# A change to a kernel

A Trainium2 kernel in Tile. Each change is traced through the code before it is run; then its result is given, and at the end why.

## The inputs

From the reference program:

~~~python
D_MODEL = 1024
BATCH = 1
SEQ = 128
DEPTH = 2
DEC_BATCH = 1
DEC_SEQ = 512
PAST_LEN = 256
GRID_W = 64
Q_BLOCK = 128
EPS = 1e-6
ROPE_BASE = 10000.0
MLA_HEADS = 8
MLA_Q_RANK = 256
MLA_KV_RANK = 128
MLA_NOPE = 64
MLA_ROPE = 32
MLA_V = 64
MLA_QK = MLA_NOPE + MLA_ROPE
RET_HEADS = 4
RET_DK = 64
RET_DV = 128
RET_CHUNK = 64
DIFF_HEADS = 4
DIFF_DH = 64
DIFF_W = DIFF_HEADS * 2 * DIFF_DH
RWKV_HEADS = 8
RWKV_HS = 64
RWKV_W = RWKV_HEADS * RWKV_HS
RWKV_W_LORA = 64
RWKV_A_LORA = 64
RWKV_G_LORA = 128
D_FF = 2816
EVEN_SIZES = (MLA_Q_RANK, MLA_KV_RANK, MLA_ROPE, RET_HEADS * RET_DK, RET_HEADS * RET_DK, RET_HEADS * RET_DV, RET_HEADS * RET_DV)
EVEN_IN = sum(EVEN_SIZES)
RWKV_SIZES = (RWKV_W, RWKV_W, RWKV_W, RWKV_W_LORA, RWKV_W_LORA, RWKV_A_LORA, RWKV_A_LORA, RWKV_G_LORA)
RWKV_IN = sum(RWKV_SIZES)
ODD_SIZES = (DIFF_W, DIFF_W, DIFF_W, RWKV_IN)
ODD_IN = sum(ODD_SIZES)
kernel_name = 'hybrid_diffusion_prefix_trunk_step'
~~~

The reference program's inputs, by name, type and shape:

~~~text
x_prompt: float32 [1, 128, 1024]
x_sample: float32 [1, 512, 1024]
cache_mla_ckv: float32 [1, 1, 256, 128]
cache_mla_krope: float32 [1, 1, 256, 32]
state_ret: float32 [1, 1, 2, 4, 64, 128]
cache_diff_k: float32 [1, 1, 256, 4, 2, 64]
cache_diff_v: float32 [1, 1, 256, 4, 128]
state_rwkv: float32 [1, 1, 2, 8, 64, 64]
c: float32 [1, 1024]
c_ctx: float32 [1024]
ada_w: float32 [2, 1024, 6144]
ada_b: float32 [2, 6144]
norm_mix_g: float32 [2, 1024]
norm_ffn_g: float32 [2, 1024]
w_out: float32 [2, 1024, 1024]
ffn_up: float32 [2, 1024, 5632]
ffn_conv_w: float32 [2, 3, 5632]
ffn_conv_b: float32 [2, 5632]
ffn_down: float32 [2, 2816, 1024]
a_w_in: float32 [1, 1024, 1952]
mla_q_norm: float32 [1, 256]
mla_kv_norm: float32 [1, 128]
mla_w_uq: float32 [1, 256, 768]
mla_w_ukv: float32 [1, 128, 1024]
mla_qn: float32 [1, 96]
mla_kn: float32 [1, 96]
ret_decay: float32 [1, 2, 4]
ret_gn: float32 [1, 512]
b_w_in: float32 [1, 1024, 3456]
diff_qn: float32 [1, 64]
diff_kn: float32 [1, 64]
diff_lam: float32 [1, 4, 64]
diff_gn: float32 [1, 512]
rwkv_mu: float32 [1, 1920]
rwkv_w0: float32 [1, 2, 512]
rwkv_w_up: float32 [1, 2, 64, 512]
rwkv_a0: float32 [1, 2, 512]
rwkv_a_up: float32 [1, 2, 64, 512]
rwkv_g_up: float32 [1, 128, 512]
rwkv_k_k: float32 [1, 512]
rwkv_k_a: float32 [1, 512]
rwkv_r_k: float32 [1, 8, 64]
rwkv_gn: float32 [1, 512]
~~~

## The kernel

This version passes the check below. Parts that the changes do not touch are left out, as marked.

~~~python
import math
from contextlib import ExitStack, contextmanager
import numpy as np
import concourse.bass as bass
import concourse.tile as tile
from concourse import mybir
F32 = mybir.dt.float32
F32R = mybir.dt.float32r
I32 = mybir.dt.int32
AF = mybir.ActivationFunctionType
OP = mybir.AluOpType
AX = mybir.AxisListType
PSUM = bass.MemoryType.PSUM
D = 1024
LAT, CTX, TOK, PAST = 512, 128, 640, 256
FF = 2816
NFT = FF // 128
EPS = 1e-6
# ... lines 19 to 25 stand in the diff
    ("cw0", 132), ("cw1", 132), ("cb0", 44), ("cb1", 44), ("qnorm", 2), ("kvnorm", 1),
    ("qn", 1), ("kn", 1), ("qn1", 1), ("kn1", 1), ("retgn", 4), ("diffgn", 4),
    ("mu", 15), ("kk", 4), ("ka", 4), ("rk", 4), ("rgn", 4), ("a0", 8),
]
_ROW = [("qnr", 32), ("knr", 32), ("dqn", 64), ("dkn", 64), ("decay", 8), ("lam", 256)]
_CST = [("cosm", 128), ("sinm", 128), ("reta", 128), ("retb", 128),
        ("qpf", 128), ("qpb", 128), ("kpf", 1), ("kpb", 1)]
_CST2 = [("tri0", 130), ("tri1", 130), ("mask", 128), ("blk2", 2)]
_CST3 = [("st64", 32), ("st128", 32), ("sel", 512)]
def _offs(spec):
    d, o = {}, 0
    for n, w in spec:
        d[n] = (o, w)
        o += w
    return d, o
VOFF, VLEN = _offs(_VEC)
# ... lines 42 to 45 left out
def _rope_tables(rot):
    n = rot // 4
    t = np.arange(LAT)
# ... lines 49 to 85 left out
def _consts3():
    out = np.zeros((128, C3LEN), np.float32)
    st = out[:, C3OFF["st64"][0]:]
    st[:64, 0] = 1.0
    st[64:, 1] = 1.0
    st[:, 32:34] = 1.0 / 128
# ... lines 92 to 96 left out
def _fm(v):
    return np.asarray(v).reshape(-1, 128).T
def _layout(x):
# ... lines 100 to 102 left out
    o["xT"] = np.ascontiguousarray(xs.T.reshape(8, 128, TOK))
# ... lines 104 to 137 left out
    o["ident"] = np.eye(128, dtype=np.float32)
# ... lines 139 to 146 left out
    cq, ckv, kr, rq, rk, rv, rg = np.split(wa, np.cumsum([256, 128, 32, 256, 256, 512]), axis=1)
    o["wa_fm"] = fm_w(np.concatenate([cq, ckv, rq, rk, rg], 1))
    o["wa_tm"] = tm_w(np.concatenate([rv, kr], 1), 272)
    o["w_uq"] = a["mla_w_uq"][0].reshape(2, 128, 768)
    o["w_ukv"] = np.ascontiguousarray(a["mla_w_ukv"][0].reshape(128, 8, 2, 64).transpose(0, 2, 1, 3)).reshape(128, 1024)
    o["ckvT"] = np.ascontiguousarray(a["cache_mla_ckv"][0, 0].T)
# ... lines 153 to 166 left out
    for l in range(2):
        o[f"w_out{l}"] = fm_w(a["w_out"][l])
        o[f"up{l}"] = fm_w(a["ffn_up"][l])
# ... lines 170 to 173 left out
NSTEP = {"dense": 64, "mla_proj": 35, "mla_attn": 61, "retention": 30, "ada_side": 18, "pre": 36, "lb": 32, "lc": 5, "steps": 13}
# ... lines 175 to 178 left out
class Side:
    def __init__(self, gen, tc):
        self.gen, self.tc, self.acc, self.marks = gen, tc, 0.0, [None] * (LAG + 1)
# ... lines 182 to 186 left out
    def step(self):
# ... lines 188 to 190 left out
        if m is not None:
# ... lines 192 to 195 left out
def weave(bg, rate, *parts):
    ev = []
    for i, (g, b, e) in enumerate(parts):
# ... lines 199 to 202 left out
    for _, i in ev:
        n0 = len(bg.traced()) if bg is not None else 0
        next(parts[i][0], None)
        if bg is not None:
            bg.mark(n0)
            bg.acc += rate / len(ev)
            while bg.acc >= 1:
                bg.acc -= 1
                bg.step()
    for g, _, _ in parts:
        for _ in g:
            pass
class Trunk:
    def __init__(self, tc, a, stack):
        self.tc, self.nc, self.a = tc, tc.nc, a
        self.st = stack
        ent = stack.enter_context
        self.cp = ent(tc.tile_pool(name="consts", bufs=1))
        self.sp = ent(tc.tile_pool(name="sp", bufs=6))
        self.dp = ent(tc.tile_pool(name="dram", bufs=2, space=bass.MemoryType.DRAM))
        self.n = 0
        self.jobs, self.cur, self.dma_at, self.split_at = [], 0, 0, 0
        self.raw, self.ready = {}, {}
        self.RA, self.SA = 4, 1
        self.limit = 1 << 30
    def pool(self, name, bufs=1, side="right"):
        return self.tc.tile_pool(name=self.nm(name), bufs=bufs, side=side, reuse_waits="tile")
    def psum(self, name, bufs=1):
# ... lines 231 to 238 stand in the diff
        with self.psum("psp", ps) as self.psp, self.psum("mmp", mm) as self.mmp:
            yield
    def X(self, s):
        return self.xp.tile([128, TOK], F32, name=self.nm(s), tag="x")
    def xload(self, src, eng=None):
        self.x = []
        for k in range(8):
            t = self.xp.tile([128, TOK], F32, name=self.nm("x"), tag="x")
            (eng or self.nc.scalar).dma_start(t, src[k])
            self.x.append(t)
    def spill(self, tiles, tag):
        ds = []
        for i, t in enumerate(tiles):
            d = self.dp.tile([128, TOK], F32, name=self.nm("sp"), tag=f"{tag}{i}")
# ... lines 253 to 255 left out
    @contextmanager
    def tpool(self, n, w=TOK):
        prev = getattr(self, "tp", None)
        with self.pool("tp", n) as p:
            self.tp, pw, self.tw = p, getattr(self, "tw", 0), w
            yield p
        self.tp, self.tw = prev, pw
    def A(self, s="a", dt=F32R, w=TOK):
        t = self.actp.tile([128, TOK], dt, name=self.nm(s), tag="act")
        return t[:, :w]
    def nm(self, s):
        self.n += 1
        return f"{s}{self.n}"
    def T(self, s="t", w=TOK, dt=F32):
        t = self.tp.tile([128, self.tw], dt, name=self.nm(s), tag="t")
        return t[:, :w]
    def W(self, s="w", w=1024, dt=F32):
        t = self.wp.tile([128, 1024], dt, name=self.nm(s), tag="w")
        return t[:, :w]
    def S(self, s, w, tag=None):
        return self.sp.tile([128, w], F32, name=self.nm(s), tag=tag or f"s{w}", bufs=12 if w == 1 else 3)
    def MM(self):
        return self.mmp.tile([128, 1024], F32, name=self.nm("mm"), tag="mm")
    def PS(self, s="ps"):
        return self.psp.tile([128, 512], F32, name=self.nm(s), tag="ps")
    def vec(self, n, j=0, w=1):
        o, _ = VOFF[n]
# ... lines 283 to 289 left out
    def setup(self):
# ... lines 291 to 294 left out
        self.ident = self.cp.tile([128, 128], F32, name="ident")
        nc.scalar.dma_start(self.ident, a["ident"])
# ... lines 297 to 299 left out
        for i, v in enumerate((1.0 / D, 1.0 / 256, 1.0 / 128, 1.0 / 64)):
            nc.gpsimd.memset(self.invd[:, i:i + 1], v)
        self.ada = [self.cp.tile([128, 48, 2], F32, name=f"ada{l}") for l in range(2)]
        self.nx = None
# ... lines 304 to 307 left out
        nc.scalar.activation(th, cT, AF.Tanh, scale=0.5)
# ... lines 309 to 311 left out
    def setup_late(self):
        nc, a = self.nc, self.a
        self.rt = self.cp.tile([128, RLEN], F32, name="rt")
        for t, src in ((self.rt, bass.AP(tensor=a["row"].tensor, offset=a["row"].offset, ap=[[0, 128], [1, RLEN]])), (self.ct, a["cst"])):
            i = nc.sync.dma_start(t, src)
# ... lines 317 to 319 left out
        sel = self.W("sel", 512)
        nc.sync.dma_start(sel, a["cst3"][:, 64:])
        nc.gpsimd.tensor_copy(self.sel.rearrange("p a f -> p (a f)"), sel)
    def job(self, kind, ap, shape):
        self.jobs.append((kind, ap, shape))
    def pump(self, upto_split):
        nc = self.nc
        upto_split = min(upto_split, len(self.jobs), self.limit)
        def fetch(upto):
            while self.dma_at < min(upto, len(self.jobs), self.limit):
                kind, ap, n = self.jobs[self.dma_at]
                t = self.W("raw", n)
# ... lines 332 to 334 left out
        fetch(self.split_at + self.RA)
        while self.split_at < upto_split:
            kind, ap, n = self.jobs[self.split_at]
            t = self.raw.pop(self.split_at)
            if kind == "w":
                hi, lo = self.W("hi", n, F32R), self.W("lo", n, F32R)
                nc.scalar.copy(hi, t)
                nc.vector.tensor_tensor(lo, t, hi.bitcast(F32), op=OP.subtract)
# ... lines 343 to 346 left out
            fetch(self.split_at + self.RA)
    def get(self, ahead=None):
        self.pump(self.cur + 1 + (self.SA if ahead is None else ahead))
        r = self.ready.pop(self.cur)
        self.cur += 1
        return r
    def jobs_fm(self, name, m, k0=0, nk=8):
        ap = self.a[name][m]
        self.job("w", ap[:, k0 * 128:(k0 + nk) * 128], nk * 128)
    def split(self, src, w=TOK, hi_eng="act", lo_eng="dve"):
        hi, lo = self.T("hi", w, F32R), self.T("lo", w, F32R)
        self.split_to(hi, lo, src, hi_eng, lo_eng)
        return hi, lo
    def split_to(self, hi, lo, src, hi_eng="act", lo_eng="dve"):
        nc = self.nc
        if hi_eng == "act":
            nc.scalar.copy(hi, src)
        else:
            nc.vector.tensor_copy(hi, src)
        e = nc.vector if lo_eng == "dve" else nc.gpsimd
        e.tensor_tensor(lo, src, hi.bitcast(F32), op=OP.subtract)
    def fm_tile(self, acts, nks, w=TOK):
        g = self.fm_steps(acts, nks, w)
        while True:
            try:
                next(g)
            except StopIteration as e:
                return e.value
    def fm_steps(self, acts, nks, w=TOK):
        nc = self.nc
        ps = self.MM()
# ... lines 378 to 382 left out
        for nk in nks:
            hi, lo = self.get()
            for k in range(nk):
                ah, al = acts[done]
                ws = slice(k * 128, k * 128 + 128)
                first, last = done == 0, done == total - 1
# ... lines 389 to 399 left out
        for _ in range(n):
# ... lines 401 to 404 left out
    def bcast(self, cols, mm=None):
# ... lines 406 to 410 left out
        for t in range(5):
# ... lines 412 to 415 left out
            for i in range(n):
                nc.tensor.matmul(mm[i * m:i * m + m, ts], cols[:, t, i:i + 1].to_broadcast([128, m]), self.ident, start=True, stop=True,
                                 skip_group_check=True)
        return mm[:, :TOK]
    def fm_rstd(self, accs, inv_cols):
        rv = self.fm_rstd_cols(accs, inv_cols)
        return [self.bcast(rv[:, :, i:i + 1]) for i in range(len(accs))]
    def fm_rstd_cols(self, accs, inv_cols):
        nc = self.nc
        na = len(accs)
        ps = self.PS("sum")
        for i, acc in enumerate(accs):
            for t in range(5):
                nc.tensor.matmul(ps[:, t * na + i:t * na + i + 1], acc[:, t * 128:t * 128 + 128],
                                 self.invd[:, inv_cols[i]:inv_cols[i] + 1], start=True, stop=True)
        x = self.S("ms", 5 * na)
        nc.vector.tensor_scalar(x, ps[:, :5 * na], EPS, None, op0=OP.add)
        r = self.rsqrt(x, 5 * na)
        return r.rearrange("p (t n) -> p t n", t=5)
    def sq_add(self, k):
        nc = self.nc
        if k == 0:
            self.acc = self.np_.tile([128, TOK], F32, name=self.nm("acc"), tag="n")
            nc.scalar.activation(self.acc, self.x[0], AF.Square)
        else:
            s = self.np_.tile([128, TOK], F32, name=self.nm("sq"), tag="n")
            nc.scalar.activation(s, self.x[k], AF.Square)
            nc.vector.tensor_tensor(self.acc, self.acc, s, op=OP.add)
# ... lines 444 to 448 left out
    def ada_group(self, l, g):
        nc = self.nc
        ps = self.PS("ada")
        for k in range(8):
            pieces = [self.get(), self.get()]
            for j in range(4):
                nc.tensor.matmul(ps[32 * j:32 * j + 32, :], self.cs[:, k, :], pieces[j // 2][:, (j % 2) * 512:(j % 2) * 512 + 512],
                                 start=k == 0, stop=k == 7, skip_group_check=True)
            yield
        s = self.W("adas", 512)
        nc.scalar.copy(s, ps)
        pt = self.PS("adat")
        for t in range(4):
            nc.tensor.transpose(pt[:, t * 128:t * 128 + 128], s[:, t * 128:t * 128 + 128], self.ident)
        ab = self.vec(f"ab{l}", 16 * g, 16).rearrange("p (j t) -> p j t", t=4)
        nc.vector.tensor_tensor(
            self.ada[l][:, 16 * g:16 * g + 16, :].rearrange("p (j t) c -> p j t c", t=4),
            pt.rearrange("p (t j c) -> p j t c", t=4, c=32)[:, :, :, 0:2],
            ab[:, :, :, None].to_broadcast([128, 4, 4, 2]), op=OP.add)
        yield
    def ada_half(self, c0):
        nc = self.nc
        ps = self.PS("ada")
        for k in range(8):
            p = self.get(0)
            for j in range(2):
                nc.tensor.matmul(ps[32 * j:32 * j + 32, :], self.cs[:, k, :], p[:, j * 512:j * 512 + 512],
                                 start=k == 0, stop=k == 7, skip_group_check=True)
        s = self.W("adas", 512)
        nc.scalar.copy(s[0:64], ps[0:64])
        pt = self.PS("adat")
        for t in range(4):
            nc.tensor.transpose(pt[:, t * 64:t * 64 + 64], s[0:64, t * 128:t * 128 + 128], self.ident[0:64, 0:64])
        ab = self.vec("ab0", c0, 8).rearrange("p (j t) -> p j t", t=4)
        nc.vector.tensor_tensor(
            self.ada[0][:, c0:c0 + 8, :].rearrange("p (j t) c -> p j t c", t=4),
            pt[:, :256].rearrange("p (t j c) -> p j t c", t=4, c=32)[:, :, :, 0:2],
            ab[:, :, :, None].to_broadcast([128, 2, 4, 2]), op=OP.add)
    def ada_v(self, l, part, k, cond):
        return self.ada[l][:, part * 8 + k, cond:cond + 1]
    def norm_am(self, l, which):
        nc = self.nc
        sc = 1 if which == "m" else 4
        g = self.vec(f"ng{which}{l}", 0, 8)
        am = self.sp.tile([128, 8, 2], F32, name=self.nm("am"), tag="am", bufs=2)
        nc.vector.scalar_tensor_tensor(am, self.ada[l][:, sc * 8:sc * 8 + 8, :], 1.0, g[:, :, None].to_broadcast([128, 8, 2]),
                                       op0=OP.add, op1=OP.mult)
        return am
    def norm_mod(self, side):
        nc = self.nc
        (rb,) = self.fm_rstd([self.acc], [0])
        xr = []
        for k in range(8):
            xr.append(self.T("xr"))
            nc.vector.tensor_tensor(xr[k], self.x[k], rb, op=OP.mult)
        self.ada_half(8)
        am = self.norm_am(0, "m")
        for k in range(8):
            for c, s in ((0, slice(0, LAT)), (1, slice(LAT, TOK))):
                nc.vector.tensor_scalar(xr[k][:, s], xr[k][:, s], am[:, k, c:c + 1], None, op0=OP.mult)
# ... lines 509 to 512 left out
        for k in range(8):
            hi, lo = self.A("hi"), self.A("lo")
            for c, s in ((0, slice(0, LAT)), (1, slice(LAT, TOK))):
                sh = self.ada_v(0, 0, k, c)
                nc.scalar.activation(hi[:, s], xr[k][:, s], AF.Identity, bias=sh)
                nc.vector.scalar_tensor_tensor(lo[:, s], xr[k][:, s], sh, hi[:, s].bitcast(F32), op0=OP.add, op1=OP.subtract)
            h.append((hi, lo))
            if k == 0:
                self.pump(self.cur + 1)
        return h
    def norm_begin(self, l, which, pool):
        nc = self.nc
        am = self.norm_am(l, which)
        sh = self.ada[l][:, (0 if which == "m" else 24):, :][:, 0:8, :]
        shh, shl = (self.sp.tile([128, 8, 2], F32R, name=self.nm(n), tag=n, bufs=2) for n in ("shh", "shl"))
        nc.vector.tensor_copy(shh, sh)
        nc.vector.tensor_tensor(shl, sh, shh.bitcast(F32), op=OP.subtract)
        self.nx = (l, am, (shh, shl), pool, [])
    def norm_k(self, k):
        nc = self.nc
        l, am, shs, pool, h = self.nx
        hi, lo = (pool.tile([128, TOK + 2], F32R, name=self.nm(n), tag="h") for n in ("hhi", "hlo"))
        for c, s in ((0, slice(0, LAT)), (1, slice(LAT, TOK))):
            nc.scalar.activation(hi[:, s], self.x[k][:, s], AF.Identity, scale=am[:, k, c:c + 1])
            nc.vector.scalar_tensor_tensor(lo[:, s], self.x[k][:, s], am[:, k, c:c + 1], hi[:, s].bitcast(F32), op0=OP.mult, op1=OP.subtract)
        for t, sh in zip((hi, lo), shs):
            nc.gpsimd.tensor_copy(t[:, TOK:], sh[:, k])
        h.append((hi, lo))
    def norm_end(self, us, rb):
        nc = self.nc
        h = self.nx[-1]
        self.nx = None
        p0 = self.fm_tile(h, [8], TOK + 2)
        rv = self.fm_rstd_cols([self.acc], [0])
        p1 = self.fm_tile(h, [8], TOK + 2)
        for t0, t1 in ((0, 4), (4, 5)):
            ps = self.PS("rb")
            for t in range(t0, t1):
                nc.tensor.transpose(ps[:, (t - t0) * 128:(t - t0) * 128 + 128], rv[:, t].to_broadcast([128, 128]), self.ident)
            nc.scalar.copy(rb[:, t0 * 128:t1 * 128], ps[:, :(t1 - t0) * 128])
        p2 = self.fm_tile(h, [8], TOK + 2)
        self.fm_norm(h, us[0], rb, p0)
        self.fm_norm(h, us[1], rb, p1)
        self.fm_norm(h, us[2], rb, p2)
        return h
    def fm_norm(self, h, u, rb, ps=None):
        nc = self.nc
        if ps is None:
            ps = self.fm_tile(h, [8], TOK + 2)
        sh = self.sp.tile([128, 2], F32, name=self.nm("shv"), tag="shv", bufs=4)
        nc.vector.tensor_copy(sh, ps[:, TOK:])
        for c, (s, o) in enumerate(((slice(0, LAT), slice(1, 513)), (slice(LAT, TOK), slice(515, 643)))):
            nc.vector.tensor_tensor(u[:, o], ps[:, s], rb[:, s], op=OP.mult)
            nc.scalar.activation(u[:, o], u[:, o], AF.Identity, bias=sh[:, c:c + 1])
    def residual(self, l, part, m, ps, first=True, last=True):
        nc = self.nc
        x = self.x[m]
        for c, s in ((0, slice(0, LAT)), (1, slice(LAT, TOK))):
            nc.vector.scalar_tensor_tensor(x[:, s], ps[:, s], self.ada_v(l, part, m, c), x[:, s], op0=OP.mult, op1=OP.add)
        if last:
            self.sq_add(m)
            if self.nx is not None:
                self.norm_k(m)
    def ffn_jobs(self, l, ada=False):
        ks = [0]
        for b in UP_BLOCKS:
            ks.append(ks[-1] + b)
        seq = []
        nb = len(UP_BLOCKS)
        for b in range(nb):
            for i in range(ks[b], ks[b + 1]):
                if b and i == ks[b]:
                    continue
                seq.append(("u", i))
            if b + 1 < nb:
                seq.append(("u", ks[b + 1]))
# ... lines 589 to 630 stand in the diff
                        nc.vector.scalar_tensor_tensor(ac, u[:, 0:642], cv[:, 0, f:f + 1], ac, op0=OP.mult, op1=OP.add)
                        nc.vector.scalar_tensor_tensor(ac, u[:, 2:644], cv[:, 2, f:f + 1], ac, op0=OP.mult, op1=OP.add)
                        halves.append(ac)
                    ga, gb = halves
                    th = self.T("th", 642)
# ... lines 636 to 656 stand in the diff
            self.residual(l, 2, m, ps)
    def head_sums(self, sqs, stat, mmt, tile):
        nc = self.nc
        r = mmt()
        st = self.c3[:, 32 * stat:32 * stat + 32]
        for b, e in ((192, 512), (512, 832)):
            for p in range(4):
                nc.tensor.matmul(r[32 * p:32 * p + 32, b:e], st, sqs[p][:, b - 192:e - 192], start=True, stop=True, skip_group_check=True)
        rows = tile(F32)
        nc.scalar.copy(rows, r[:, 192:832])
        tr = mmt()
        for t in range(5):
            nc.tensor.transpose(tr[:, t * 128:t * 128 + 128], rows[:, t * 128:t * 128 + 128], self.ident)
        x = self.S("ms", 40)
        nc.vector.tensor_scalar(x.rearrange("q (t p i) -> q t p i", t=5, p=4),
                                tr[:, :TOK].rearrange("q (t p j) -> q t p j", t=5, p=4)[:, :, :, 0:2], EPS, None, op0=OP.add)
        return self.rsqrt(x, 40)
    def head_rows(self, r, mmt, tile):
# ... lines 675 to 678 left out
        hi = self.sp.tile([128, 40], F32R, name=self.nm("rh"), tag="rh", bufs=2)
        nc.vector.tensor_copy(hi, r)
        hv, rv = (x.rearrange("q (t p i) -> q t p i", t=5, p=4) for x in (hi.bitcast(F32), r))
        nc.vector.tensor_copy(cv[:, :, :, 0:2], hv)
        nc.vector.tensor_tensor(cv[:, :, :, 2:4], rv, hv, op=OP.subtract)
        tr = mmt()
        for t in range(5):
            nc.tensor.transpose(tr[:, t * 128:t * 128 + 128], c[:, t * 128:t * 128 + 128], self.ident)
        rows = tile(F32R)
        nc.scalar.copy(rows, tr[:, :TOK])
        return (rows,)
    def head_bcast(self, rows, p, mmt):
        mm = mmt()
        for b, e in ((192, 512), (512, 832)):
            for i, r in enumerate(rows):
                self.nc.tensor.matmul(mm[:, b:e], self.sel[:, p], r[:, b - 192:e - 192], start=i == 0, stop=i == len(rows) - 1)
        return mm[:, 192:832]
    def even_jobs(self):
        for m in range(3):
            self.jobs_fm("wa_fm", m)
        for g in range(2):
            for k0, nk in ((0, 3), (3, 3), (6, 2)):
                self.job("w", self.a["wa_tm"][g][:, k0 * 272:(k0 + nk) * 272], nk * 272)
        for k in range(2):
            self.job("w", self.a["w_uq"][k], 768)
        self.job("w", self.a["w_ukv"], 1024)
        for m in range(3, 11):
            self.jobs_fm("wa_fm", m)
    def log1p_tab(self, lg, dec):
# ... lines 708 to 712 left out
        nc.scalar.activation(u, ab, AF.Exp, scale=-1.0)
# ... lines 714 to 723 left out
    def even_mix(self, side):
        nc = self.nc
        dram = lambda n, sh: self.dp.tile(sh, F32, name=n, tag=n)
        D = dict(q=dram("mq", [5, 96, 1024]), k=dram("mk", [7, 96, 1024]), v=dram("mv", [7, 128, 512]), g=dram("rg", [4, 128, TOK]))
        with self.pool("e0") as self.ep, self.tpool(6) as self.ta:
# ... lines 729 to 731 left out
            v = [self.ep.tile([128, 512], F32, name=f"rv{i}") for i in range(5)]
            with self.tpool(4):
                rq, rk = ([self.T(n) for _ in range(2)] for n in ("rq", "rk"))
                with self.tpool(14):
# ... lines 736 to 738 left out
                with self.pool("mp") as mp:
                    self.RA = 1
                    wq = [self.get(0) for _ in range(3)]
                    weave(None, 0, (self.dense(h, rq, rk, D, mp), *W1[:2]), (self.mla_proj(cqn, ccs, kr, wq, D, mp), *W1[2:]))
                    del h, wq, cqn
                    self.RA = 4
                with self.pool("mt", 2) as mp, self.pool("rt", 4) as rp:
                    o = [(self.A("ohi"), self.A("olo")) for _ in range(4)]
                    ro = []
                    weave(None, 0, (self.mla_attn(D, o, mp), *W2[:2]), (self.retention(rq, rk, v, D, ro, rp), *W2[2:4]), (side, *W2[4:]))
            for t in ro:
                hi, lo = self.A("ohi"), self.A("olo")
                self.split_to(hi, lo, t)
                o.append((hi, lo))
        return o
    def dense(self, h, rq, rk, D, mp):
        nc = self.nc
        for m in range(8):
            ps = yield from self.fm_steps(h, [8])
            if m < 2:
                nc.scalar.copy(rq[m], ps)
            elif m < 4:
                nc.scalar.mul(rk[m - 2], ps, 0.125)
            else:
                t = mp.tile([128, TOK], F32, name=self.nm("rg"), tag="rg", bufs=2)
                nc.scalar.activation(t, ps, AF.Tanh, scale=0.5)
# ... lines 765 to 769 left out
    def even_in(self, h, v, kr, side):
        nc, a = self.nc, self.a
        cq = []
        for m in range(3):
            ps = self.fm_tile(h, [8])
            t = self.T("cq")
            nc.scalar.copy(t, ps)
            cq.append(t)
            if m == 0:
                for _ in side:
                    pass
        sq = [self.T("csq") for _ in range(3)]
# ... lines 782 to 784 left out
        for g in range(2):
            ws = [self.get(0) for _ in range(3)]
            for t in range(5):
                ps = self.PS("rv")
                n = 0
                for bi, nk in enumerate((3, 3, 2)):
                    hi, lo = ws[bi]
                    for k in range(nk):
                        ah, al = h[bi * 3 + k]
# ... lines 794 to 827 left out
        hi, lo = self.get(0)
# ... lines 829 to 862 left out
    def mla_proj(self, cqn, ccs, kr, wq, D, mp):
# ... lines 864 to 886 left out
        for tt in range(5):
# ... lines 888 to 891 left out
            for g in range(2):
                n = 0
                for k in range(2):
                    hi, lo = wq[k]
                    ah, al = cqn[k]
# ... lines 897 to 905 left out
            src = cqn[2]
# ... lines 907 to 939 left out
    def softmax_p(self, sc, n, scale, tag="mx"):
# ... lines 941 to 943 left out
        nc.vector.tensor_scalar(mx, mx, scale, None, op0=OP.mult)
        p = self.W("p", n)
        nc.scalar.activation(p, sc, AF.Exp, bias=mx, scale=scale, accum_out=sm)
        nc.vector.reciprocal(sm, sm)
        return p, sm
    def mla_attn(self, D, o, mp):
        nc = self.nc
        scale = 96 ** -0.5
# ... lines 952 to 961 left out
        def s1(p, qt, kv):
# ... lines 963 to 980 left out
        def s2(p, qt, kv, ps):
# ... lines 982 to 1015 left out
    def retention(self, rq, rk, v, D, ro, rp):
# ... lines 1017 to 1027 left out
        nc.scalar.activation(cd, lgp, AF.Exp, scale=128.0)
# ... lines 1029 to 1114 left out
        al = lambda dt: self.A("hr", dt)
# ... lines 1116 to 1132 left out
            def tile(s, w, bufs, dt=F32):
                return qp.tile([128, w], dt, name=self.nm(s), tag=s, bufs=bufs)
# ... lines 1135 to 1213 left out
    def odd_in(self, hp):
        nc, a = self.nc, self.a
        self.xs = self.spill(self.x, "xs")
        dram = lambda n, sh: self.dp.tile(sh, F32, name=n, tag=n)
        D = dict(q=dram("dq", [2, 2, 4, 64, 5, 128]), k=dram("dk", [2, 2, 4, 64, 7, 128]), v=dram("dv", [5, 128, 512]),
                 vt=dram("dvt", [2, 5, 128, 512]), y=dram("dy", [128, 4, TOK]), o=dram("do", [3, 128, TOK]), u=dram("du", [2, 4, 128, TOK]),
                 f=dram("df", [5, 128, 1664]), wd=dram("dwd", [128, TOK]))
        with self.pool("wd") as wp:
            self.rwkv_in(D, wp)
        return D
# ... lines 1224 to 1260 left out
    def diff_attn(self, D, ap, scp, trp):
        nc, a = self.nc, self.a
        nlam = self.diff_lam(ap)
        scale = 64 ** -0.5
# ... lines 1265 to 1284 left out
        def s1(q, k, qt, so):
# ... lines 1286 to 1308 left out
        def s2(w, v, qt, o, so, ms):
# ... lines 1310 to 1358 left out
    def rwkv_in(self, D, wp):
# ... lines 1360 to 1364 left out
        us = [wp.tile([128, 644], F32, name=f"ru{i}") for i in range(3)]
# ... lines 1366 to 1382 left out
        rb = wp.tile([128, TOK], F32, name="rb")
        am = self.nx[1]
# ... lines 1385 to 1437 left out
    def rwkv_kk(self, ks, store, wp):
# ... lines 1439 to 1449 left out
        al = lambda dt: self.A("hr", dt)
# ... lines 1451 to 1458 left out
    RTAG = {"fs": (1664, 2), "hq": (1792, 8), "t": (512, 7), "kb": (768, 2), "w": (1024, 3), "f": (512, 3), "sv": (512, 4), "g": (256, 7), "pe": (8, 6), "ys": (256, 2), "yv": (256, 2)}
    def R(self, s, w=512, tag="t"):
        n, bufs = self.RTAG[tag]
# ... lines 1462 to 1480 left out
    def rwkv_scan(self, F, D, kp, bg):
# ... lines 1482 to 1497 left out
        st = a["srw"].rearrange("p (d q v) -> p d q v", d=2, q=4)
# ... lines 1499 to 1565 left out
        for _ in bg.gen:
            pass
    def rwkv_out(self, D, rp, o):
# ... lines 1569 to 1578 left out
        al = lambda dt: self.A("hr", dt)
# ... lines 1580 to 1608 left out
    def rw_pre(self, F, f, d, tt, L, hs, ex):
        nc = self.nc
        lo, hi = slice(0, 64), slice(64, 128)
        ts = slice(tt * 128, tt * 128 + 128)
        wp = self.PS("wp")
        nc.tensor.matmul(wp, f["wx"][0:65], F["wup"][d][0:65, :], start=True, stop=True)
        lw = self.R("lw")
        nc.scalar.activation(lw, wp, AF.Tanh, scale=0.5)
# ... lines 1617 to 1627 left out
        nc.scalar.activation(ix, lpv, AF.Exp, scale=-1.0)
# ... lines 1629 to 1631 left out
        am = self.PS("am").rearrange("p (a t) -> p a t", a=4)
# ... lines 1633 to 1647 left out
        bp = self.PS("bp")[:, :128]
# ... lines 1649 to 1657 left out
        kkv, rv = (self.rw_view(f[n], d) for n in ("kk", "r"))
        mk = self.c2v("mask")[:, None, :].to_broadcast([128, 4, 128])
        HQ = []
        kbs = []
        for q in range(2):
            hq = self.R("hq", 1792, "hq")
            st = [hq[:, i * 512:i * 512 + 512].rearrange("p (a c) -> p a c", a=4) for i in range(2)]
            kt = hq[:, 1024:1536].rearrange("p (s a f) -> p s a f", s=2, a=4)
            rb = hq[:, 1536:1792].rearrange("p (a c) -> p a c", a=4)
# ... lines 1667 to 1740 left out
    def rw_leaf_c(self, L, X11, zb):
        nc = self.nc
        for hs in range(2):
            ps = self.PS("lf")
            tp, zp = ps[:, 0:256], ps[:, 256:512]
            X11h = self.R("X11h", 256, "g")
            for h in range(2):
                r1 = slice(h * 64, h * 64 + 32)
                nc.scalar.copy(X11h[r1].rearrange("p (s c a) -> p a s c", s=8, a=2), X11[r1, :, hs * 8:hs * 8 + 8])
            for s in range(8):
                for h in range(2):
                    r1, r2 = slice(h * 64, h * 64 + 32), slice(h * 64 + 32, h * 64 + 64)
                    nc.tensor.matmul(tp[r2, s * 32:s * 32 + 32], L[r1, hs * 8 + s, 32:64], X11h[r1, s * 32:s * 32 + 32],
                                     start=True, stop=True, skip_group_check=True, tile_position=(h * 64, h * 64 + 32))
            yield
            tt = self.R("tt", 256, "g")
            for h in range(2):
                r2 = slice(h * 64 + 32, h * 64 + 64)
                nc.scalar.copy(tt[r2], tp[r2])
            for s in range(8):
                for h in range(2):
                    r1, r2 = slice(h * 64, h * 64 + 32), slice(h * 64 + 32, h * 64 + 64)
                    nc.tensor.matmul(zp[r1, s * 32:s * 32 + 32], tt[r2, s * 32:s * 32 + 32], zb[r2, hs * 8 + s, 32:64],
                                     start=True, stop=True, skip_group_check=True, tile_position=(h * 64 + 32, h * 64))
            yield
            for h in range(2):
                r1 = slice(h * 64, h * 64 + 32)
                nc.vector.tensor_scalar(zb[r1, hs * 8:hs * 8 + 8, 32:64], zp[r1].rearrange("p (s c) -> p s c", s=8), -1.0, None, op0=OP.mult)
    def rw_v(self, D, d, tt, q):
        nc = self.nc
        SV = self.R("SV", 512, "sv").rearrange("p (a s v) -> p a s v", a=4, s=2)
        for half in (slice(64, 128), slice(0, 64)):
# ... lines 1773 to 1775 left out
    def rw_step(self, F, D, H, zb, d, tt, q, SV, nxt, sc, g):
        nc = self.nc
        lo, hi = slice(0, 64), slice(64, 128)
        HQ, pec, hs = H
        st, kt, rb = HQ[q]
        pe = pec[:, :, q]
        parts = ((lo, 0), (hi, 1))
        need = nxt is not None or g == 0
        gy = up = F["pa"][d]
        yp = F["yp"][d]
        yv = self.y_load(D, d, tt, q) if g else None
        for p in range(4):
            for rw, s in parts:
                nc.tensor.matmul(gy[rw, p], st[s][:, p, 0:64], SV[:, p, s, :], start=True, stop=True, skip_group_check=True)
        G = self.R("G", 256, "g").rearrange("p (a v) -> p a v", a=4)
        nc.scalar.copy(G, gy)
        for p in range(4):
            for rw, s in parts:
                nc.tensor.matmul(yp[rw, p], SV[:, p, s, :], st[s][:, p, 64:128], start=p == 0, stop=False, skip_group_check=True)
        yield
        for p in range(4):
            for rw, s in parts:
                nc.tensor.matmul(up[rw, p], zb[rw, hs * 8 + q * 4 + p], G[rw, p], start=True, stop=True, skip_group_check=True)
        for rw, s in parts:
            nc.scalar.mul(SV[rw, :, s, :], up[rw], -1.0)
        yield
        if need:
            sp = gy
            for p in range(4):
                for rw, s in parts:
                    nc.tensor.matmul(sp[rw, p], kt[:, s, p], SV[:, p, s, :], start=True, stop=True, skip_group_check=True)
# ... lines 1807 to 1809 left out
            nc.vector.tensor_tensor(new, new, pe[:, :, None].to_broadcast([128, 4, 64]), op=OP.mult)
            sc[d] = new
            if nxt is None:
                nc.sync.dma_start(self.a["srw_o"][:, d * 256:d * 256 + 256], new.rearrange("p a v -> p (a v)"))
            else:
                for rw, s in parts:
                    nc.scalar.copy(nxt[rw, :, s, :], new[rw])
        yield
        for p in range(4):
            for rw, s in parts:
                nc.tensor.matmul(yp[rw, p], SV[rw, p, s, :], rb[rw, p], start=False, stop=True, skip_group_check=True)
        t0 = tt * 128 + 64 * (1 - q if d else q)
        ys = self.R("ys", 256, "ys").rearrange("p (a t) -> p a t", a=4)
        if t0 not in self.ydone:
            self.ydone.add(t0)
            nc.scalar.copy(ys[:, :, ::-1] if d else ys, yp)
            nc.sync.dma_start(D["y"][:, :, t0:t0 + 64], ys)
            return
        if yv is None:
            yv = self.y_load(D, d, tt, q)
        r = slice(None, None, -1 if d else 1)
        nc.vector.tensor_tensor(ys[:, :, r], yp, yv[:, :, r], op=OP.add)
        nc.sync.dma_start(D["y"][:, :, t0:t0 + 64], ys)
    def y_load(self, D, d, tt, q):
        t0 = tt * 128 + 64 * (1 - q if d else q)
        if t0 not in self.ydone:
            return None
        yv = self.R("yv", 256, "yv").rearrange("p (a t) -> p a t", a=4)
        self.nc.sync.dma_start(yv, D["y"][:, :, t0:t0 + 64])
        return yv
    def run(self):
        nc = self.nc
        self.xp = self.st.enter_context(self.pool("xp", 8, "left"))
        std = self.st.enter_context(ExitStack())
        std.enter_context(self.std())
        self.setup()
        for i in (1, 0):
            if i == 0:
                self.job("w", self.a["w_ukv"], 1024)
            for k in range(8):
                self.job("a", self.a["ada"][0, k * 128:k * 128 + 128, i * 1024:i * 1024 + 1024], 1024)
        self.even_jobs()
        self.ada_jobs(0, 1)
        self.ada_jobs(0, 2)
        for m in range(8):
            self.jobs_fm("w_out0", m)
        seq0 = self.ffn_jobs(0, ada=True)
        self.odd_jobs()
        self.limit = len(self.jobs)
        for k in (0, 4):
            for m in range(8):
                self.jobs_fm("w_out1", m, k, 4)
        seq1 = self.ffn_jobs(1)
# ... lines 1863 to 1868 stand in the diff
            side = ada_side(0, (1, 2))
# ... lines 1870 to 1896 stand in the diff
    with ExitStack() as st:
        Trunk(tc, a, st).run()
def _unpack(r):
    xs = np.ascontiguousarray(r["yT"].reshape(D, TOK).T)
    y_s, y_p = xs[None, :LAT], xs[None, LAT:]
    ckv = r["ckv"].T[None, None]
    kr = r["krope"][None, None]
    sret = r["sret_o"].reshape(2, 64, 2, 2, 128).transpose(2, 3, 0, 1, 4).reshape(1, 1, 2, 4, 64, 128)
    dk = r["dk_o"].reshape(1, 1, 128, 4, 2, 64)
    dv = r["dv_o"].reshape(1, 1, 128, 4, 128)
    srw = r["srw_o"].reshape(2, 64, 2, 4, 64).transpose(2, 3, 0, 4, 1).reshape(1, 1, 2, 8, 64, 64)
    return tuple(np.ascontiguousarray(v) for v in (y_p, y_s, ckv, kr, sret, dk, dv, srw))
def kernel(**inputs):
    import concourse.bacc as bacc
    from concourse.bass_utils import run_bass_kernel_spmd
# ... lines 1912 to 1920 left out
~~~

## The check

Each version is built for the chip and then run in the instruction-level simulator with its race detector on. The run must end, and the outputs must be finite and agree with the reference within bounds. A version can fail by a data race, a semaphore race, a deadlock, NaN or inf, wrong values, a read of memory that it has not written, or a refusal by the build. The simulator fills memory that was never written with NaN and refuses most reads of bytes that still belong to an earlier tile. Tile gives a tile its slot at its first write; tiles of one tag take their slots in the order in which the code first writes them, while other ready work may be reordered; a deadlock over slots is found when the kernel is built. The race detector takes semaphore waits and drains, with what follows from them, as order. Queue order serves between TensorE's matmuls and transposes, except in the row-tile case below; on another engine it does not order a compute instruction's write after an earlier compute instruction's read, whatever the distance. It also counts as data races, when nothing orders them, two engines on one PSUM bank and 32-partition quadrant, reads included; two matmuls from different row tiles of one tiling mode into one bank and quadrant; and two Pool instructions in which different Q7 cores both read or both write the same 16 partitions, the cores being counted from each operand's start partition. A wait on an engine's compute instruction covers its earlier compute instructions. Most reads of SBUF or PSUM bytes last written under another tensor's name are refused, padding included.

## Change 1, to the kernel above

~~~diff
--- before.py
+++ after.py
@@ -19,7 +19,7 @@
 GRID_W = 64
 LAM_INIT = 0.8 - 0.6 * math.exp(-0.3)
 M0 = 192
-UP_BLOCKS = (6, 6, 5, 5)
+UP_BLOCKS = (4, 4, 4, 4, 3, 3)
 RW_ORDER = (4, 5, 6, 7, 12, 13, 0, 1, 2, 3, 14, 8, 9, 10, 11)
 _VEC = [
     ("cT", 16), ("ngm0", 8), ("ngm1", 8), ("ngf0", 8), ("ngf1", 8), ("ab0", 48), ("ab1", 48),
@@ -231,8 +231,11 @@
         return self.tc.tile_pool(name=self.nm(name), bufs=bufs, space=PSUM)
     @contextmanager
     def std(self):
-        with self.pool("wp", 12, "left") as self.wp, self.pool("actp", 16, "left") as self.actp, \
-                self.pool("npool", 3, "left") as self.np_:
+        with self.pool("wp", 12, "left") as self.wp, self.pool("npool", 3, "left") as self.np_:
+            yield
+    @contextmanager
+    def acts(self):
+        with self.pool("actp", 16, "left") as self.actp:
             yield
     @contextmanager
     def banks(self, mm, ps):
@@ -589,42 +592,163 @@
             for m in range(8):
                 seq.append(("d", b, m, ks[b], ks[b + 1] - ks[b]))
         na = 0
+        def up(i):
+            for f in (i, NFT + i):
+                self.job("a", self.a[f"up{l}"][f], 1024)
+        up(0)
+        nu = 1
         for j, s in enumerate(seq):
             if j > 1 and ada and na < 27:
                 g, k = divmod(na, 9)
                 if k < 8:
                     self.ada_jobs(1, g, k)
                 na += 1
-            if s[0] == "u":
-                self.jobs_fm(f"up{l}", s[1])
-                self.jobs_fm(f"up{l}", NFT + s[1])
-            else:
+            if self.ups_at(seq, j):
+                up(nu)
+                nu += 1
+            if s[0] == "d":
                 self.jobs_fm(f"down{l}", s[2], s[3], s[4])
         return seq
+    def ups_at(self, seq, j):
+        s, n = seq[j], seq[j + 1:j + 2]
+        if s[0] == "u":
+            return bool(n) and n[0][0] == "u"
+        return s[2] == 4 and s[1] + 1 < len(UP_BLOCKS)
+    def up_ops(self):
+        nc = self.nc
+        g, u = self.get(), self.get()
+        a11, a12, a21, a22 = g[:, :512], g[:, 512:], u[:, :512], u[:, 512:]
+        def op(src):
+            t = self.W("op", 1024, F32R)
+            self.split_to(t[:, :512], t[:, 512:], src)
+            return t[:, :512], t[:, 512:]
+        o = {1: op(a11), 2: op(a12)}
+        s = self.W("s12")
+        s1, s2 = s[:, :512], s[:, 512:]
+        nc.vector.tensor_tensor(s1, a21, a22, op=OP.add)
+        nc.vector.tensor_tensor(s2, s1, a11, op=OP.subtract)
+        o[6] = op(s2)
+        s = self.W("s34")
+        s3, s4 = s[:, :512], s[:, 512:]
+        nc.vector.tensor_tensor(s3, a11, a21, op=OP.subtract)
+        o[7] = op(s3)
+        o[5] = op(s1)
+        nc.vector.tensor_tensor(s4, a12, s2, op=OP.subtract)
+        o[3] = op(s4)
+        o[4] = op(a22)
+        return o
+    def ffn_norm(self, l, hp):
+        nc = self.nc
+        rv = self.fm_rstd_cols([self.acc], [0])
+        rb = self.T("rb")[:, :TOK]
+        for t0, t1 in ((0, 4), (4, 5)):
+            ps = self.PS("rb")
+            for t in range(t0, t1):
+                nc.tensor.transpose(ps[:, (t - t0) * 128:(t - t0) * 128 + 128], rv[:, t].to_broadcast([128, 128]), self.ident)
+            nc.scalar.copy(rb[:, t0 * 128:t1 * 128], ps[:, :(t1 - t0) * 128])
+        am = self.norm_am(l, "f")
+        slots = [self.hb] * 12 + [hp] * 16
+        def op(src):
+            t = slots.pop().tile([128, 644], F32R, name=self.nm("h"), tag="h")
+            self.split_to(t[:, :322], t[:, 322:], src)
+            return t[:, :322], t[:, 322:]
+        h = {}
+        for k in (0, 1, 2, 3, 4, 5, 6, 7):
+            xr = self.T("xr", TOK)
+            nc.vector.tensor_tensor(xr, self.x[k], rb, op=OP.mult)
+            h[k] = self.fa.tile([128, 644], F32, name=self.nm("hn"), tag="act")
+            for c, w in ((0, 1), (513, 2), (643, 1)):
+                nc.gpsimd.memset(h[k][:, c:c + w], 0.0)
+            for c, (s, o) in enumerate(((slice(0, LAT), slice(1, 513)), (slice(LAT, TOK), slice(515, 643)))):
+                nc.scalar.activation(h[k][:, o], xr[:, s], AF.Identity, scale=am[:, k, c:c + 1], bias=self.ada_v(l, 3, k, c))
+            if k == 3:
+                b = {1: [op(h[i][:, :322]) for i in range(4)]}
+        b11, b12 = ([h[i][:, o:o + 322] for i in range(4)] for o in (0, 322))
+        b21, b22 = ([h[i + 4][:, o:o + 322] for i in range(4)] for o in (0, 322))
+        b[2] = [op(t) for t in b21]
+        t12 = [self.T("t12", 644) for _ in range(4)]
+        t1, t2 = ([t[:, o:o + 322] for t in t12] for o in (0, 322))
+        for i in range(4):
+            nc.vector.tensor_tensor(t1[i], b12[i], b11[i], op=OP.subtract)
+            nc.vector.tensor_tensor(t2[i], b22[i], t1[i], op=OP.subtract)
+        b[6] = [op(t) for t in t2]
+        for i in range(4):
+            nc.vector.tensor_tensor(b12[i], b22[i], b12[i], op=OP.subtract)
+        b[7] = [op(t) for t in b12]
+        b[5] = [op(t) for t in t1]
+        b[3] = [op(t) for t in b22]
+        for i in range(4):
+            nc.vector.tensor_tensor(b21[i], b21[i], t2[i], op=OP.subtract)
+        b[4] = [op(t) for t in b21]
+        return b
+    def bank(self):
+        return self.bp.tile([128, 512], F32, name=self.nm("bk"), tag="b")
+    def product(self, ps, w, act, first=True):
+        nc = self.nc
+        hi, lo = w
+        for k in range(4):
+            ws = slice(k * 128, k * 128 + 128)
+            ah, al = act[k]
+            for j, (wt, at) in enumerate(((hi, ah), (hi, al), (lo, ah))):
+                nc.tensor.matmul(ps, wt[:, ws], at, start=first and k == 0 and j == 0, stop=k == 3 and j == 2, skip_group_check=True)
+    def up_pair(self, o, b, us):
+        nc = self.nc
+        ug, uu = us
+        v = [self.vp.tile([128, 322], F32, name=self.nm("v"), tag="v") for _ in range(3)]
+        p1, p2, p7 = (self.bank()[:, :322] for _ in range(3))
+        self.product(p1, o[1], b[1])
+        nc.scalar.copy(v[0], p1)
+        self.product(p2, o[2], b[2])
+        nc.vector.tensor_tensor(ug[:, :322], p2, v[0], op=OP.add)
+        self.product(p1, o[6], b[6], first=False)
+        nc.scalar.copy(v[1], p1)
+        self.product(p7, o[7], b[7])
+        self.product(p1, o[5], b[5], first=False)
+        nc.scalar.copy(v[2], p1)
+        nc.vector.tensor_tensor(uu[:, 322:], p7, v[2], op=OP.add)
+        self.product(p1, o[3], b[3], first=False)
+        nc.scalar.copy(ug[:, 322:], p1)
+        self.product(p7, o[4], b[4], first=False)
+        nc.vector.tensor_tensor(uu[:, :322], p7, v[1], op=OP.add)
+    def down_tile(self, acts, l, m, last):
+        nc = self.nc
+        hi, lo = self.get()
+        ps = [self.bank()[:, :320] for _ in range(2)]
+        n = len(acts)
+        for k, (ah, al) in enumerate(acts):
+            ws = slice(k * 128, k * 128 + 128)
+            for j, (wt, at) in enumerate(((hi, ah), (hi, al), (lo, ah))):
+                for i in range(2):
+                    nc.tensor.matmul(ps[i], wt[:, ws], at[:, i * 320:i * 320 + 320], start=k == 0 and j == 0, stop=k == n - 1 and j == 2)
+        x = self.x[m]
+        for i, a, e, c in ((0, 0, 320, 0), (1, 320, LAT, 0), (1, LAT, TOK, 1)):
+            nc.vector.scalar_tensor_tensor(x[:, a:e], ps[i][:, a - i * 320:e - i * 320], self.ada_v(l, 5, m, c), x[:, a:e], op0=OP.mult, op1=OP.add)
+        if last:
+            self.sq_add(m)
+            if self.nx is not None:
+                self.norm_k(m)
     def ffn(self, l, seq, hp, side=None):
         nc = self.nc
-        tc = self.tc
-        with self.tpool(7, 644), self.pool("ffn") as fp:
-            us = [fp.tile([128, 644], F32, name=f"u{l}{i}") for i in range(3)]
-            rb = fp.tile([128, TOK], F32, name=f"rb{l}")
-            for u in us:
-                for c in (0, 513, 514, 643):
-                    nc.gpsimd.memset(u[:, c:c + 1], 0.0)
+        with self.psum("bk", 7) as self.bp, self.psum("psp", 1) as self.psp, self.tpool(5, 644), self.pool("ffn") as fp, \
+                self.pool("hb", 12) as self.hb,                 self.pool("fa", 10, "left") as self.fa, self.pool("fv", 3) as self.vp:
             cv = self.vec(f"cw{l}", 0, 132).rearrange("p (t f) -> p t f", t=3)
-            h = self.norm_end(us, rb)
+            self.RA = 2
+            ops = self.up_ops()
+            b = self.ffn_norm(l, hp)
             acts = {}
-            nu = 0
             for j, s in enumerate(seq):
                 if j > 1 and side is not None:
                     next(side, None)
                 if s[0] == "u":
                     i = s[1]
+                    us = [fp.tile([128, 644], F32, name=self.nm("u"), tag="u", bufs=3) for _ in range(2)]
+                    cur, ops = ops, None
+                    self.up_pair(cur, b, us)
+                    del cur
+                    if self.ups_at(seq, j):
+                        ops = self.up_ops()
                     halves = []
-                    for f in (i, NFT + i):
-                        u = us[nu % 3]
-                        if nu > 2:
-                            self.fm_norm(h, u, rb)
-                        nu += 1
+                    for f, u in zip((i, NFT + i), us):
                         ac = self.T("ac", 642)
                         nc.scalar.activation(ac, u[:, 1:643], AF.Identity, scale=cv[:, 1, f:f + 1],
                                              bias=self.vec(f"cb{l}", f))
@@ -636,21 +760,23 @@
                     nc.scalar.activation(th, ga, AF.Tanh, scale=0.5)
                     nc.vector.scalar_tensor_tensor(th, th, 1.0, ga, op0=OP.add, op1=OP.mult)
                     nc.vector.scalar_tensor_tensor(th, th, 0.5, gb, op0=OP.mult, op1=OP.mult)
-                    hi, lo = self.A("ahi"), self.A("alo")
+                    hi, lo = (self.fa.tile([128, 644], F32R, name=self.nm(n), tag="act")[:, :TOK] for n in ("ahi", "alo"))
                     for d, q in ((slice(0, LAT), slice(0, LAT)), (slice(LAT, TOK), slice(LAT + 2, TOK + 2))):
                         nc.scalar.copy(hi[:, d], th[:, q])
                         nc.vector.tensor_tensor(lo[:, d], th[:, q], hi[:, d].bitcast(F32), op=OP.subtract)
                     acts[i] = (hi, lo)
                 else:
-                    _, b, m, k0, nk = s
-                    if l == 0 and b == len(UP_BLOCKS) - 1 and m == 0:
-                        del h
+                    _, bk, m, k0, nk = s
+                    if self.ups_at(seq, j):
+                        ops = self.up_ops()
+                    if l == 0 and bk == len(UP_BLOCKS) - 1 and m == 0:
+                        del b
                         self.norm_begin(1, "m", hp)
-                    ps = self.fm_tile([acts[k] for k in range(k0, k0 + nk)], [nk])
-                    self.residual(l, 5, m, ps, last=b == len(UP_BLOCKS) - 1)
+                    self.down_tile([acts[k] for k in range(k0, k0 + nk)], l, m, bk == len(UP_BLOCKS) - 1)
                     if m == 7:
                         for k in range(k0, k0 + nk):
                             del acts[k]
+            self.RA = 4
     def w_out(self, l, o):
         for m in range(8):
             ps = self.fm_tile(o, [len(o)])
@@ -1863,6 +1989,8 @@
         def ada_side(l, gs):
             for g in gs:
                 yield from self.ada_group(l, g)
+        acts = std.enter_context(ExitStack())
+        acts.enter_context(self.acts())
         with self.banks(2, 4):
             for k in range(8):
                 self.sq_add(k)
@@ -1870,27 +1998,34 @@
             o = self.even_mix(side)
             for _ in side:
                 pass
-        oc = self.st.enter_context(self.pool("oc"))
+        with self.banks(3, 2):
+            self.w_out(0, o)
+            del o
+        acts.close()
+        with self.pool("hp", 16) as hp:
+            self.ffn(0, seq0, hp, ada_side(1, (0, 1, 2)))
+            acts.enter_context(self.acts())
+            with self.banks(3, 2):
+                D = self.odd_in(hp)
+        std.close()
+        oct = self.st.enter_context(ExitStack())
+        oc = oct.enter_context(self.pool("oc"))
         self.c2 = oc.tile([128, C2LEN], F32, name="c2")
         nc.scalar.dma_start(self.c2, self.a["cst2"])
         self.bsum = oc.tile([128, TOK], F32, name="bsum")
-        with self.banks(3, 2), self.pool("hp", 16) as hp:
-            self.norm_begin(0, "f", hp)
-            self.w_out(0, o)
-            del o
-            self.ffn(0, seq0, hp, ada_side(1, (0, 1, 2)))
-            D = self.odd_in(hp)
-        std.close()
         self.rwkv(D)
         std.enter_context(self.std())
+        acts = std.enter_context(ExitStack())
+        acts.enter_context(self.acts())
         self.limit = 1 << 30
         with self.banks(3, 2):
             o = self.odd_out(D)
-            with self.pool("hp", 16) as hp:
-                self.norm_begin(1, "f", hp)
-                self.w_out(1, o)
-                del o
-                self.ffn(1, seq1, hp)
+            oct.close()
+            self.w_out(1, o)
+            del o
+        acts.close()
+        with self.pool("hp", 16) as hp:
+            self.ffn(1, seq1, hp)
         for k in range(8):
             nc.sync.dma_start(self.a["yT"][k], self.x[k])
 def trunk(tc, a):
~~~

### Trace

1. Hunks in order.
- `UP_BLOCKS` becomes (4,4,4,4,3,3), sum 22 = `NFT`.
- `std()` loses `actp`; a new `acts()` opens it on the left side.
- `ffn_jobs` queues the up weights as "a" jobs, two per index, placed by `ups_at`.
- New helpers: `up_ops` (W tiles), `ffn_norm` (28 "h" tiles, 8 "act" tiles), `bank` (tag "b"), `product`, `up_pair`, `down_tile`.
- `ffn` opens its own PSUM pools (7+1 banks) and the pools tp 5, ffn, hb 12, fa 10, fv 3.
- `run` reorders pools: `oc` opens after `odd_in`, and `actp` closes around each ffn.

2. Is the seven-product algebra right? Blocks: a11, a12 are the K halves of the gate tile, a21, a22 of the up tile; b1x, b2x are K halves, columns split at 322. `s1`=a21+a22, `s2`=s1-a11, `s3`=a11-a21, `s4`=a12-s2; t1=b12-b11, t2=b22-t1, `b[7]`=b22-b12, `b[4]`=b21-t2.
- ug left = P2+P1, which is right.
- p1 then holds P1+P6 (v1), then +P5 (v2), then +P3, which is the gate's right half.
- uu right = P7+v2, right. uu left = P7+P4+v1, where `b[4]` carries the negated sign of the usual T4, so the plus sign is right.

The in-place `b12[i]` update follows the t1 and t2 reads, and `b21[i]` is rewritten after `b[2]`. The algebra holds.

3. Who writes the halo columns of `u` now that its memsets are gone? `up_pair` writes 0:322 and 322:644 of both tiles, so all bytes have a writer. `h[k]` is zeroed at 0, 513-514 and 643. Column 0 gives a zero product. Column 513 is index 191 of the right half: P1+P6+P5 cancels A11b11+(S2-S1)b11, leaving rounding only. The hi/lo split keeps this small; finite and near zero, though no longer exact.

4. Does job order match consumption? seq is u0..u4, d(0,0..7), u5..u8, d(1,..), and so on. Jobs at each j are ada, then up, then down. `ffn` at each j runs `next(side)`, then for "u" the pair and `up_ops`, for "d" `up_ops` and then the down get. First: up(0) before the loop meets the first `up_ops`. u0 to u3 have a "u" next and queue up 1 to 4; u4 queues none; d(0,4) queues up 5 ahead of its down job. Last: block 4 fetches 17, 18, 19, d(4,4) gives 20, u20 gives 21, u21 nothing. That is 22 in all. Ada takes 27 turns with k=8 empty, matching eight yields plus the final one. The "a" kind's return stands in lines 343-346, left out; `ada_group` slices its result as a 1024-wide tile, and `up_ops` uses it the same way.

5. W has 12 slots: can `up_ops` block itself? Worst case is d(b,4): after the second get, g, u, the next down's hi and lo, and two raws live (`self.RA = 2`). At op(s3): g, u, s12, s34, ops 1, 2, 6 make 7, plus 4 is 11, and the new one is 12. At op(s1), op 7 is added, which makes 13. Does that close a cycle? g's last reader is `s4`, which needs only s12 and the already placed s34, not op(s1), so g can be released first. Then op(s4): u, s34, five ops, 4 gives 11 plus one. op(a22): u, six ops, 4 gives 11 plus one. No cycle.

6. Seven ops stay live while d 4 to 7 run: 7, current hi/lo 2, raws 2, next hi/lo 2, so 13. The current pair's matmuls need only older acts and two banks, so those slots return. The same holds for ada pieces: their matmuls do not need the later lo tile. First entry, with four raws already fetched: g, u, g1, u1, g2, peaking at 12.

7. Other slot counts. `slots.pop()` takes 16 from hp (ops 1, 2, 6, 7), then 12 from hb (5, 3, 4); exactly 28. `norm_k` later asks 16 of hp's "h" tiles, starting after u21, when the products have been read. fa: 8 `hn` tiles, then pairs; at u4 five pairs are 10 tiles, block 0 frees eight, and u8 again makes 10. tp: rb plus xr, then four t12, then ac, ac, th. fp: three `u`, first written ug then uu, in creation order; a second pair waits only on earlier ac reads. None closes a loop.

8. PSUM. ffn runs outside every `banks`: 7+1 = 8 banks. `product(..., first=False)` adds to p1 after a ScalarE copy read it; the Trainium skill's PSUM page allows a synchronised read mid-accumulation, and it adds where bits are set. Each tile owns its bank, so no other start clears them, and Tile orders copy against matmul. In `down_tile` the two interleaved groups lie in different banks. VectorE adds take one PSUM input and v from SBUF, legal by the same page. psp has one buffer: "sum", "rb", "rb" come in sequence, then `ada` is held over yields; `adat` is written after `scalar.copy(s, ps)` releases it, and nothing else in the loop uses psp.

9. `down_tile` residual: (1,320,512) reads ps[1] 0:192 and (1,512,640) reads 192:320, with gates c 0 and 1. Correct. `sq_add` occurs at `last`, and `w_out` still calls it through `residual`, so `self.acc` exists for `ffn_norm`; `self.nx` is None there, as `norm_end` cleared it.

10. Pool nesting. Left: xp, wp, npool, then actp or fa. `acts.close()` pops the top before fa opens; it reopens for `odd_in`, and `std.close()` unwinds it. oc is on the right and closes after `odd_out`. Does `odd_in` need c2 or bsum, now made later? Most of `rwkv_in`, which it calls, is left out; the printed uses of c2 are in `rw_pre`, afterwards.

11. Space in ffn, bytes per partition, each tile padded to 32: xp 20480, wp 49152, npool 7680, fa 25920, hp 41472, tp 12960, ffn 7776, hb 31104, fv 3936; sum 200480. The SBUF page's usable space is about 208 KiB, leaving about 12,300 for consts and sp. Named constants: vectors 2200, row table 1696, sel 2048, ident 512, ada 768, cs about 1024, c3 256; near 8500. That leaves about 3,800 for sp's small tiles (among them s40 480, rh 320, am, shh, shl about 384, s5, s1). It appears to fit narrowly; the unprinted tiles keep the sum from being closed.

12. Weighing: no race, bad read, wrong index or slot cycle was found. The remaining risks are the narrow space, a refusal at build, and an unseen use of c2 inside `odd_in`. The riskiest new access is the accumulation onto p1 after its read, closed by `start=first and k == 0 and j == 0` and `skip_group_check=True`, with one bank per tile. The forecast is a pass.

Verdict before the run: it passes the check (chance of passing: 72 in 100).

### Result

The version passed the check.

## Why change 1 passed

A near version deadlocked:

~~~text
DeadlockException: Deadlock detected!
Tile lo1032_5284 (needed by I-5286, InstTensorTensor from kernel.py::345) is waiting for a slot of tag 'w' of pool 'wp2' (bufs=12); all of that tag's slots are held by hi1031_5283, op988_5064, op989_5067, op991_5073, op993_5078, op994_5081, op995_5085, op996_5088, raw1023_5238, raw1026_5244, raw1027_5250, raw1030_5281.
If the tiles on a line above must be live at the same time, raise bufs= for their tag or give some of them another tag.
  line 2041, in kernel: with tile.TileContext(nc, schedule_with_timeline_sim=True) as tc:
~~~

From that version to this one:

~~~diff
--- before.py
+++ after.py
@@ -597,4 +597,5 @@
                 self.job("a", self.a[f"up{l}"][f], 1024)
         up(0)
+        nu = 1
         for j, s in enumerate(seq):
             if j > 1 and ada and na < 27:
@@ -603,10 +604,15 @@
                     self.ada_jobs(1, g, k)
                 na += 1
-            if s[0] == "u":
-                if s[1] + 1 < NFT:
-                    up(s[1] + 1)
-            else:
+            if self.ups_at(seq, j):
+                up(nu)
+                nu += 1
+            if s[0] == "d":
                 self.jobs_fm(f"down{l}", s[2], s[3], s[4])
         return seq
+    def ups_at(self, seq, j):
+        s, n = seq[j], seq[j + 1:j + 2]
+        if s[0] == "u":
+            return bool(n) and n[0][0] == "u"
+        return s[2] == 4 and s[1] + 1 < len(UP_BLOCKS)
     def up_ops(self):
         nc = self.nc
@@ -727,4 +733,5 @@
                 self.pool("hb", 12) as self.hb,                 self.pool("fa", 10, "left") as self.fa, self.pool("fv", 3) as self.vp:
             cv = self.vec(f"cw{l}", 0, 132).rearrange("p (t f) -> p t f", t=3)
+            self.RA = 2
             ops = self.up_ops()
             b = self.ffn_norm(l, hp)
@@ -738,5 +745,6 @@
                     cur, ops = ops, None
                     self.up_pair(cur, b, us)
-                    if i + 1 < NFT:
+                    del cur
+                    if self.ups_at(seq, j):
                         ops = self.up_ops()
                     halves = []
@@ -760,4 +768,6 @@
                 else:
                     _, bk, m, k0, nk = s
+                    if self.ups_at(seq, j):
+                        ops = self.up_ops()
                     if l == 0 and bk == len(UP_BLOCKS) - 1 and m == 0:
                         del b
@@ -767,4 +777,5 @@
                         for k in range(k0, k0 + nk):
                             del acts[k]
+            self.RA = 4
     def w_out(self, l, o):
         for m in range(8):
~~~

The tightest place is tag "w" with 12 slots. In the near version the message lists hi1031, seven `op` tiles and four raws as holders: 12 in all, with lo1032 the thirteenth. The seven match the seven operands of one `up_ops`, so they are likely the next index's set.

That version called `up_ops` at every "u" but the final index (`if i + 1 < NFT:`). At a block's end the next index's operands then stayed live across all eight down tiles, until a later `up_pair`. Its raw window had not been narrowed to two.

Here `ups_at` returns false for a "u" followed by a "d". The operands are instead made at `s[2] == 4`, and `ffn_jobs` applies the same test, so job order still matches. Operands overlap only down tiles 4 to 7. `self.RA = 2` also narrows the raw window: seven operands, one hi/lo pair and two raws make 11. A following pair reuses slots that the earlier pair's matmuls free, and those matmuls need only older acts and two banks. That is reasoning from the code; the rule that a tile waits for a slot of its tag is the message's. No run separates these two measures, or the `del cur` that came with them, and the message does not say which job each raw belongs to.

On a chip. No chip run of this version is shown, and a pass in the simulator leaves that open.

The trace in hindsight. Steps 5 and 6 decided it: they counted tag "w" and found the releasing readers. Step 6 left the `adas` tile, which also takes a "w" slot, out of its count.

False: step 11, "row table 1696"; `_ROW` sums to 456 floats, 1824 bytes, so 8504 becomes 8632 and about 3,700 remains. Step 9, "as `norm_end` cleared it": before the first `ffn` the printed line is `self.nx = None` in `setup`; the caller of `norm_end` is left out. Step 3, "Column 0 gives a zero product": that holds for the gate tile alone; in the up tile P6, P7 and P4 are not zero there, since they read column 322 through `t2` and `b[7]`, and they cancel only to rounding. Step 4, "block 4 fetches 17": d(3,4) queues 17, in block 3; the total of 22 stands.

Steps 4, 10 and 11 rested partly on left-out lines. The pass settles the space, the "a" jobs' return and the later c2 for this build.

To carry over. When operands are prefetched from a tag shared with a job queue, count that tag where the prefetched set lives longest, adding the raw window and the tile being split, and check that at least one slot's last reader can run without the waiting tile.
